# A change to a kernel

A Trainium2 kernel in raw Bass. Each change is traced through the code before it is run; then its result is given, and at the end why.

## The inputs

From the reference program:

~~~python
D_MODEL = 1024
BATCH = 1
SEQ = 512
DEPTH = 2
N_MIXERS = 2
N_SSD_LAYERS = (DEPTH + 1) // 2
N_HGRN_LAYERS = DEPTH // 2
SSD_EXPAND = 2
SSD_D_INNER = SSD_EXPAND * D_MODEL
SSD_HEAD_DIM = 64
SSD_N_HEADS = SSD_D_INNER // SSD_HEAD_DIM
SSD_N_GROUPS = 4
SSD_HEADS_PER_GROUP = SSD_N_HEADS // SSD_N_GROUPS
SSD_D_STATE = 128
SSD_CONV_WIDTH = 4
SSD_CHUNK = 128
SSD_BC_DIM = SSD_N_GROUPS * SSD_D_STATE
SSD_CONV_DIM = SSD_D_INNER + 2 * SSD_BC_DIM
SSD_IN_DIM = SSD_D_INNER + SSD_CONV_DIM + SSD_N_HEADS
HGRN_EXPAND = 128
HGRN_N_HEADS = D_MODEL // HGRN_EXPAND
HGRN_HEAD_V = D_MODEL // HGRN_N_HEADS
HGRN_CHUNK = 64
HGRN_IN_DIM = 4 * D_MODEL
D_FF = 4 * D_MODEL
PLE_DIM = 256
DEEPNORM_ALPHA = (2.0 * DEPTH) ** 0.25
DEEPNORM_BETA = (8.0 * DEPTH) ** -0.25
LN_EPS = 1e-5
RMS_EPS = 1e-5
DEPTH_2 = 1
N_MEM = 256
MIX_WIDTH = D_MODEL
MEM_HEADS = 4
MEM_WIDTH = MIX_WIDTH // 4
MEM_HEAD_DIM = MEM_WIDTH // MEM_HEADS
MAIN_WIDTH = MIX_WIDTH - MEM_WIDTH
MLA_HEADS = 12
def setup_inputs(seed=0):
    out = dict(first_inputs(seed))
    for name, value in second_inputs(seed + 1).items():
        if name != "x":
            out[name + "_2"] = value
    return out
def setup_inputs(seed=0):
    import zlib
    import numpy as np
    out = dict(_drawn_inputs(seed))
    spreads = {}
    factors = {'ssd_conv_b': 6.378,
     'ssd_d': 8.0,
     'ssd_norm_w': 8.0,
     'hgrn_norm_w': 8.0,
     'norm_g_l0_2': 8.0,
     'q_norm_g_l0_2': 8.0,
     'kv_norm_g_l0_2': 8.0,
     'mem_norm_g_l0_2': 8.0,
     'final_norm_g_2': 2.785}
    for name, (base, spread) in spreads.items():
        noise = np.random.default_rng([zlib.crc32(name.encode()), seed]).standard_normal(out[name].shape)
        drawn = base * np.exp(spread * noise) if base else spread * noise
        out[name] = __import__('jax').numpy.asarray(drawn.astype(out[name].dtype))
    for name, factor in factors.items():
        out[name] = (out[name] * factor).astype(out[name].dtype)
    return out
~~~

## The kernel

This version passes the check below. Parts that the changes do not touch are left out, as marked.

~~~python
from contextlib import ExitStack
import numpy as np
import concourse.bass as bass
from concourse import mybir
ALU = mybir.AluOpType
ACT = mybir.ActivationFunctionType
AX = mybir.AxisListType
F32 = mybir.dt.float32
I32 = mybir.dt.int32
F32R = mybir.dt.float32r
ds = bass.ds
P = 128
T = 512
NT = T // P
D = 1024
KD = D // P
HALF = 512
NHALF = D // HALF
DEPTH = 2
ALPHA = (2.0 * DEPTH) ** 0.25
LN_EPS = 1e-5
RMS_EPS = 1e-5
EPS = 1e-6
ARENA = 29920
DFF = 4 * D
KF = DFF // P
PLE = 256
KP = PLE // P
S_IN = 2 * D
S_HEADS, S_P, S_GROUPS, S_N = 32, 64, 4, 128
S_HPG = S_HEADS // S_GROUPS
# ... lines 32 to 37 left out
KS = S_IN // P
# ... lines 39 to 58 left out
B_G, B_B, B_SN, B_NG, B_MG, B_QG, B_KG, B_HG = 0, 32, 64, 80, 88, 96, 99, 101
B_ROWS = 102
# ... lines 61 to 81 left out
class Banks:
    def __init__(self):
        self.before = [0] * 8
        self.table = {}
    def stage(self, stage, uses, turns=1):
        per = [0] * 8
        for name, b in uses:
            self.table[stage, name] = (b, self.before[b] + per[b], b)
            per[b] += 1
        for name, b in uses:
            bank, first, _ = self.table[stage, name]
            self.table[stage, name] = (bank, first, per[bank])
        for b in range(8):
            self.before[b] += per[b] * turns
    def at(self, stage, name, i=0):
        bank, first, per = self.table[stage, name]
        return bank, first + i * per
def first_and_last(k, n):
    return {"start": k == 0, "stop": k == n - 1}
def build(nc, x, p, cst, par_a, par_b, w_ssd, w_dt, dt_bias, a_log, d_skip, w_ssd_out, w_hgrn, w_hgrn_out,
          ln_g, ln_b, w_mlp1, w_mlp2, w_gate, w_proj, mem, pos, w_mla, w_uq, w_ukv, w_mem, w_mla_out, fin_g, out):
    with ExitStack() as ctx:
# ... lines 104 to 111 left out
        rn = sb("rn", [P, NT, D])
        fT = sb("fT", [P, KD, T])
        fT_base = nc.sbuf_base - 4 * KD * T
# ... lines 115 to 118 left out
        col_b = sb("col_b", [P, B_ROWS])
        eps_h = sb("eps_h", [P, 1])
        pT = sb("pT", [P, DEPTH, KP, T])
# ... lines 122 to 125 left out
        arena = sb("arena", [P, ARENA])
        arena_base = nc.sbuf_base - 4 * ARENA
        psum = ctx.enter_context(nc.psum_tensor("psum", [P, 8, HALF], F32))
        tri = con[:, C_TRI:C_TRI + P]
        ones = con[:, C_ONE:C_ONE + P]
        at = [0]
        def carve(*shape):
            n = int(np.prod(shape))
            assert at[0] + n <= ARENA, (at[0], n)
            v = arena[:, at[0]:at[0] + n]
            at[0] += n
            if len(shape) == 2:
                v = v.rearrange("p (a b) -> p a b", a=shape[0])
# ... lines 139 to 160 stand in the diff
        da = carve(NT, S_HEADS)
        acs = carve(NT, S_HEADS)
        tot = carve(NT, S_HEADS)
# ... lines 164 to 188 stand in the diff
            return nc.alloc_sbuf_tensor_at(name, [P, *shape], F32R, offset=base)
        in_hi, in_lo = over("in_hi", fT_base, KD, T), over("in_lo", res_base, KD, T)
        bc_lo = over("bc_lo", gb_base, KD, 256)
# ... lines 192 to 197 stand in the diff
                return z_his[g % 2], z_lo
            first = {"bc": 2 * (g % 2), "x01": 1, "x23": 2 - 2 * (g % 2)}[unit]
# ... lines 200 to 203 left out
        w_hi, w_lo = part("w_hi", 17920, KD, HALF), part("w_lo", 22016, KD, HALF)
# ... lines 205 to 207 left out
        at[0] = 0
# ... lines 209 to 215 left out
        at[0] = 9728
# ... lines 217 to 230 left out
        at[0] = 0
# ... lines 232 to 241 left out
        at[0] = at_pre
# ... lines 243 to 250 left out
        at[0] = max(at[0], at_post)
# ... lines 252 to 266 left out
        units_begun = sem("units_begun")
        blocks_begun = sem("blocks_begun")
        high_made = sem("high_made")
        low_made = sem("low_made")
        input_high = sem("input_high")
        input_low = sem("input_low")
        bank_full = [sem(f"bank_full{b}") for b in range(8)]
        bank_free = [sem(f"bank_free{b}") for b in range(8)]
        con_in = sem("con_in")
        x_in = [sem(f"x_in{t}") for t in range(NT)]
        p_in = sem("p_in")
# ... lines 278 to 287 left out
        def sig(name):
            if name not in named:
                named[name] = sem(name)
            return named[name]
        banks = Banks()
# ... lines 293 to 307 stand in the diff
            banks.stage(stage, [(t, t) for t in range(NT)], NHALF)
        def mlp_banks(i):
            banks.stage(f"mlp{i}", [((kind, m), 4 * (u % 2) + m) for u, kind in enumerate(MLP_UNITS) for m in range(4)], QUARTERS)
            norm_banks(f"norm{i}1", 0)
# ... lines 312 to 319 stand in the diff
        banks.stage("hgrn", [(n, b) for n, b in (("q", 0), ("f", 1), ("vg0", 2), ("vg1", 3))]
# ... lines 321 to 346 left out
        out_banks("mla_out")
# ... lines 348 to 354 stand in the diff
            n_units += n
# ... lines 356 to 358 left out
        def slot_of(stage, n=0):
            return slots[(unit0[stage] + n) % 2]
        def as_k(s, cols=HALF):
            return s[:, 0:4096 // cols * cols].rearrange("p (k n) -> p k n", n=cols)
        LAND = 4 * 16
        def landed(pe, stage, n=0, i=0, per=0):
            u = unit0[stage] + n
            pe.wait_ge(units_landed[u % 2], LAND * (u // 2 + 1) + i * (LAND * (per // 2)))
        def wait_taken(eng, stage, name, i=0):
            b, n = banks.at(stage, name, i)
            eng.wait_ge(bank_free[b], n + 1)
        def wait_full(eng, stage, name, i=0):
            b, n = banks.at(stage, name, i)
            eng.wait_ge(bank_full[b], n + 1)
            return b
        def wait_filled_before(eng, stage, name, i=0):
# ... lines 375 to 377 left out
        def by_block(ap, t=NT):
            return ap.rearrange("p (t l) -> p t l", t=t)
        block = ctx.enter_context(nc.Block())
        @block.sync
        def _(sp):
            def slot_free(stage, n=0, i=0, per=0):
                u = unit0[stage] + n
# ... lines 385 to 392 stand in the diff
                    sp.sem_inc(sig("slot_given"), 1)
                elif u >= 2:
                    sp.wait_ge(units_begun, u + i * per)
                    sp.sem_inc(sig("slot_given"), 1)
                return slots[u % 2], units_landed[u % 2]
            def load(view, w, stage, n=0, i=0, per=0):
                s, done = slot_free(stage, n, i, per)
                nk = view[1]
                dst = s[:, 0:nk * view[2]].rearrange("p (k n) -> p k n", k=nk)
# ... lines 402 to 415 left out
            def load_bc(g):
                for n, c0 in enumerate((S_B, S_C)):
                    sp.dma_start(bc_w[:, :, n * P:(n + 1) * P], w3[:, :, c0 + g * S_N:c0 + (g + 1) * S_N]).then_inc(bc_in, 16)
# ... lines 419 to 423 left out
            for dst, src in ((dbias, dt_bias), (aneg, a_log), (dskip, d_skip)):
                sp.dma_start(dst, src.partition_broadcast(P)).then_inc(ssd_small_in, 16)
            sp.dma_start(s_par[0:A_ROWS, 0, :], par_a).then_inc(par_in, 16)
            sp.dma_start(s_par[0:B_ROWS, 1, :], par_b).then_inc(par_in, 16)
            load_half(0, 0, S_X)
# ... lines 429 to 436 stand in the diff
            for h in range(NHALF):
# ... lines 438 to 445 stand in the diff
            def load_mlp(i):
                def up(j, n, q):
                    load((P, KD, HALF), rows_cols(w_mlp1[i], 0, (q + j) * (2 * HALF) + n * HALF, HALF), f"mlp{i}", 4 * j + n, q, 4)
# ... lines 449 to 454 stand in the diff
                    down(1, q)
# ... lines 456 to 459 left out
            def load_ple(i):
# ... lines 461 to 463 left out
                dst = s[:, 0:KP * D].rearrange("p (k n) -> p k n", k=KP)
# ... lines 465 to 508 left out
        def _(pe):
            def claim(stage, name, i=0):
                b, n = banks.at(stage, name, i)
                if not isinstance(n, int) or n > 0:
                    pe.wait_ge(bank_free[b], n)
                return b
            def turn(b, cols, src, kp=P, mp=P):
                return pe.transpose(psum[0:mp, b, cols:cols + kp], src, con[0:kp, C_ID:C_ID + kp])
# ... lines 517 to 524 left out
            def norm_turns(stage, after):
                n = norms[0]
                norms[0] += 1
                for t in range(NT):
                    if after is not None:
                        after(t)
                    if t > 0:
                        turn_rows(stage, rn, t - 1, norm_ready, NT * n + t)
                return lambda: turn_rows(stage, rn, NT - 1, norm_ready, NT * (n + 1))
# ... lines 534 to 568 left out
            def decay_sums():
                pe.wait_ge(sig("da_ready"), 1)
                for name, left in (("acs", tri), ("tot", ones)):
                    b = claim("dt", name)
# ... lines 573 to 578 stand in the diff
                def feature_block(name, unit, hi_lo, col, waits):
# ... lines 580 to 601 left out
                def z_tile(t):
                    b = claim(stage, ("z", t))
                    tokens = slice(t * P, (t + 1) * P)
                    for k in range(KD):
# ... lines 606 to 609 left out
                        if t == 0 and k == 0:
                            m.then_inc(units_begun, 1)
# ... lines 612 to 614 left out
                    turn_dt()
# ... lines 616 to 628 stand in the diff
                    m = pe.matmul(psum[:, b, t * P:(t + 1) * P], BT[:, t * P:(t + 1) * P], CT[:, t * P:(t + 1) * P],
                                  start=True, stop=True)
                m.then_inc(bank_full[b], 1)
                b = claim(stage, "BT")
# ... lines 633 to 642 stand in the diff
                x_turn(2)
                spread_sums(6)
                z_tile(1)
                x_turn(3)
# ... lines 647 to 652 stand in the diff
                        pe.wait_ge(sig("xw_ready"), g * 4 + 4)
                    b = claim(stage, ("st", c))
                    pe.matmul(psum[:, b, :], Btok[:, c, :], xw[:, c, :], start=True, stop=True).then_inc(bank_full[b], 1)
# ... lines 656 to 672 left out
            def turn_p():
                pe.wait_ge(p_in, 16 * DEPTH)
                for i in range(DEPTH):
                    for k in range(KP):
                        b = claim("p_turn", ("p", i, k))
                        for t in range(NT):
                            m = turn(b, t * P, s_p[i][:, t, k * P:(k + 1) * P])
# ... lines 680 to 698 stand in the diff
                    landed(pe, stage, h * n_units_ + n)
                    w = as_k(slot_of(stage, h * n_units_ + n))
                    def tile(t, n=n, last=last, w=w):
                        b = t if n else claim(stage, t, h)
                        for k in range(KD):
                            m = pe.matmul(psum[:, b, :], left(n * KD + k, t), w[:, k, :],
                                          start=(n == 0 and k == 0), stop=(last and k == KD - 1))
                            if t == 0 and k == 0:
                                m.then_inc(units_begun, 1)
                        if last:
                            m.then_inc(bank_full[b], 1)
                    if last:
# ... lines 711 to 729 stand in the diff
                    if begins:
                        pe.wait_ge(low_made, first + (k + 1) + i * (per * KD))
                    if ready:
# ... lines 733 to 749 stand in the diff
                def up(n, q, cols=None, **part):
# ... lines 751 to 754 left out
                def down(h, q, **results):
                    times_parts(stage, 2 + h, lambda t, k: (hid_hi[:, k, t * P:(t + 1) * P], hid_lo[:, k, t * P:(t + 1) * P],
                                                            w_hi[:, k, :], w_lo[:, k, :]),
                                lambda t: (stage, (MLP_UNITS[2 + h], t), q), q, 4,
                                ready=None if h else lambda k: pe.wait_ge(sig("hidden_low"), (KF * i + k + 1) + q * KD), **results)
# ... lines 760 to 765 stand in the diff
# ... lines 766 to 1050 left out
        def _(act):
            def full(stage, name, i=0):
                return wait_full(act, stage, name, i)
            def turned_out(stage, t, gain=None, bias=None, name=lambda t, h: (t, h), half=0):
# ... lines 1055 to 1058 left out
                for c in range(4):
                    k = 4 * half + c
                    src, dst, g = psum[:, b, c * P:(c + 1) * P], fT[:, k, t * P:(t + 1) * P], col_b[:, gain + k:gain + k + 1]
# ... lines 1062 to 1101 left out
            act.activation(ecs, acs, ACT.Exp)
# ... lines 1103 to 1108 stand in the diff
                    act.drain()
                    b = full(stage, name)
                    act.activation(cv[:, n % 3, :], psum[:, b, :], ACT.Identity,
                                   scale=col_a[:, blk + A_CW + 3 * CONV_BLOCKS:blk + A_CW + 3 * CONV_BLOCKS + 1],
                                   bias=col_a[:, blk + A_CB:blk + A_CB + 1]).then_inc(sig("conv_begun"), 1)
# ... lines 1114 to 1116 left out
                def exp_diff(j):
# ... lines 1118 to 1124 left out
                    act.activation(Mh[:, j, :], Mh[:, j, :], ACT.Exp, scale=-1.0).then_inc(sig("exp_ready"), 1)
                def x_out(m):
                    b = full(stage, ("xt", m))
                    act.copy(xr[:, :, m * P:(m + 1) * P], by_block(psum[:, b, :])).then_inc(bank_free[b], 1)
                conv_start(0, "B", g + 16)
# ... lines 1130 to 1147 stand in the diff
                x_out(1)
# ... lines 1149 to 1157 left out
                for t in range(NT):
                    b = full(stage, ("z", t))
                    act.activation(zs[:, t, :], psum[:, b, :], ACT.Silu).then_inc(bank_free[b], 1)
# ... lines 1161 to 1185 stand in the diff
                u = part0[stage] + n
                for k in range(KD):
                    if follows:
                        act.wait_ge(blocks_begun, (u - 1) * KD + (k + 2) + i * (per * KD))
                    act.copy(w_hi[:, k, :], as_k(slot_of(stage, n))[:, k, :]).then_inc(high_made, 1)
# ... lines 1191 to 1195 left out
            def norm(stage=None, gain=None, bias=None, parts=False, meanwhile=None, before_last=None):
# ... lines 1197 to 1240 left out
            def ple(i):
                split_high(f"gate{i}", 1)
                for h in range(NHALF):
# ... lines 1244 to 1250 stand in the diff
                cols = slice(c * P, (c + 1 + (c == 2)) * P)
                act.copy(w_hi[:, :, cols], as_k(slot_of("hgrn", par))[:, :, cols]).then_inc(sig("cols_high"), 1)
# ... lines 1253 to 1278 left out
            def ends(par, h):
# ... lines 1280 to 1431 left out
        def _(dve):
            def full(stage, name, i=0):
                return wait_full(dve, stage, name, i)
# ... lines 1435 to 1457 left out
            def ssd_low(g, unit):
                hi, lo = ssd_parts(g, unit)
                raw = {"bc": bc_w, "x01": as_k(slots[0])[:, :, 0:256], "x23": as_k(slots[0])[:, :, 256:512],
                       "z": as_k(slots[1])}[unit]
                step = 1 if unit == "z" else 2
                for n in range(KD // step):
                    ks = slice(step * n, step * n + step)
                    dve.wait_ge(sig("ssd_high"), ssd_split(g, unit, n))
                    dve.tensor_tensor(lo[:, ks, :], raw[:, ks, :], hi[:, ks, :].bitcast(F32),
                                      ALU.subtract).then_inc(sig("ssd_low"), 1)
# ... lines 1468 to 1492 left out
            dve.tensor_tensor(decay_end, tot, acs, ALU.subtract).then_inc(sig("sums_ready"), 1)
            ssd_low(0, "x01")
# ... lines 1495 to 1500 stand in the diff
                    dve.wait_ge(sig("conv_begun"), g * 6 + (n + 1))
# ... lines 1502 to 1513 left out
                def x_dt(m):
                    wait_taken(dve, stage, ("xt", m))
                    dst = xdt[:, :, m * P:(m + 1) * P].rearrange("p t (h d) -> p t h d", h=2)
                    src = xr[:, :, m * P:(m + 1) * P].rearrange("p t (h d) -> p t h d", h=2)
                    h = g * S_HPG + 2 * m
                    dve.tensor_tensor(dst, src, dt_all[:, :, h:h + 2].unsqueeze(3)
                                      .broadcast_to([P, NT, 2, S_P]), ALU.mult).then_inc(sig("xdt_ready"), 1)
# ... lines 1521 to 1537 stand in the diff
                    ssd_low(g + 1, "bc")
# ... lines 1539 to 1545 left out
                for c in range(NT - 1):
# ... lines 1547 to 1551 left out
                    if c:
                        dve.tensor_tensor(prev[:, c, :], prev[:, c, :], psum[:, b, :], ALU.add).then_inc(bank_free[b], 1)
# ... lines 1554 to 1559 stand in the diff
                        dve.drain()
                    b = full(stage, ("yd", c))
                    dve.tensor_tensor(ybuf, psum[:, b, :], xr[:, c, :], ALU.add).then_inc(bank_free[b], 1)
                    if c:
# ... lines 1564 to 1567 left out
                        dve.drain()
# ... lines 1569 to 1603 stand in the diff
                    dve.bn_stats(st6[:, t, h, :], src[:, h * HALF:(h + 1) * HALF])
# ... lines 1605 to 1611 left out
            def norm(t, src, dst, eps, centred, gain=None):
# ... lines 1613 to 1623 left out
            def split_low(stage, n=0, i=0, per=0):
                first = (part0[stage] + n) * KD
                for k in range(KD):
                    dve.wait_ge(high_made, first + (k + 1) + i * (per * KD))
                    dve.tensor_tensor(w_lo[:, k, :], as_k(slot_of(stage, n))[:, k, :], w_hi[:, k, :].bitcast(F32),
                                      ALU.subtract).then_inc(low_made, 1)
# ... lines 1630 to 1634 left out
            def add_and_norm(add, meanwhile=None, before_last=None):
# ... lines 1636 to 1648 left out
                input_parts(NT - 1)
# ... lines 1650 to 1656 stand in the diff
                    dve.scalar_tensor_tensor(rn[:, t, cols], res[:, t, cols], ALPHA, psum[:, b, :], ALU.mult, ALU.add)\
                        .then_inc(bank_free[b], 1)
                for t in range(NT):
# ... lines 1660 to 1665 stand in the diff
                def hidden(n, q):
                    def low(c):
                        dve.wait_ge(sig("hidden_high"), (KF * i + 4 * n + c + 1) + q * KD)
                        dve.tensor_tensor(hid_lo[:, 4 * n + c, :], sq[:, c % 3, :], hid_hi[:, 4 * n + c, :].bitcast(F32),
                                          ALU.subtract).then_inc(sig("hidden_low"), 1)
# ... lines 1671 to 1678 left out
                def add(t, h, q):
# ... lines 1680 to 1702 left out
                add_and_norm(lambda t: add(t, 1, q),
                             before_last=lambda: split_low(f"gate{i}"))
            def ple(i):
                split_low(f"gate{i}", 1)
                dve.wait_ge(res_ready, NT * (2 * i + 2))
                for t in range(NT):
                    for h in range(NHALF):
                        cols = slice(h * HALF, (h + 1) * HALF)
                        b = full(f"proj{i}", (h, t))
                        wait_taken(dve, f"gate{i}", (h, t))
# ... lines 1713 to 1719 stand in the diff
                dve.wait_ge(sig("cols_high"), h * 3 + (c + 1))
                cols = slice(c * P, (c + 1 + (c == 2)) * P)
                dve.tensor_tensor(w_lo[:, :, cols], as_k(slot_of("hgrn", par))[:, :, cols], w_hi[:, :, cols].bitcast(F32),
                                  ALU.subtract).then_inc(sig("cols_low"), 1)
# ... lines 1724 to 1743 left out
            def from_middle(par, h, n):
                half = 64 >> n
# ... lines 1746 to 2102 left out
~~~

## The check

Each version is built for the chip and then run in the instruction-level simulator with its race detector on. The run must end, and the outputs must be finite and agree with the reference within bounds. A version can fail by a data race, a semaphore race, a deadlock, NaN or inf, wrong values, a read of memory that it has not written, or a refusal by the build. The simulator fills memory that was never written with NaN and refuses most reads of bytes that still belong to an earlier tile. The race detector takes semaphore waits and drains, with what follows from them, as order. Queue order serves between TensorE's matmuls and transposes, except in the row-tile case below; on another engine it does not order a compute instruction's write after an earlier compute instruction's read, whatever the distance. It also counts as data races, when nothing orders them, two engines on one PSUM bank and 32-partition quadrant, reads included; two matmuls from different row tiles of one tiling mode into one bank and quadrant; and two Pool instructions in which different Q7 cores both read or both write the same 16 partitions, the cores being counted from each operand's start partition. A wait on an engine's compute instruction covers its earlier compute instructions. Most reads of SBUF or PSUM bytes last written under another tensor's name are refused, padding included.

## Change 1, to the kernel above

~~~diff
--- before.py
+++ after.py
@@ -139,22 +139,24 @@
             if len(shape) == 3:
                 v = v.rearrange("p (a b c) -> p a b c", a=shape[0], b=shape[1])
             return v
-        s_par = carve(2, P)
-        at[0] = 0
+        xdt = carve(NT, HALF)
+        xw = carve(NT, HALF)
+        xr = carve(NT, HALF)
+        zs = carve(NT, HALF)
+        prev = carve(NT - 1, HALF)
+        yT_b = carve(KD, T)
+        yT_a = carve(KD, T)
+        assert at[0] == 17920
+        ring_first = at[0]
+        at[0] += 3 * KD * 256
+        cv = carve(3, T)
         BT = carve(T)
+        assert at[0] == 26112
         CT = carve(T)
         Btok = carve(NT, P)
         CBm = carve(NT, P)
-        cv = carve(3, T)
-        xr = carve(NT, HALF)
-        xdt = carve(NT, HALF)
-        xw = carve(NT, HALF)
-        Mh = carve(S_HPG, T)
-        zs = carve(NT, HALF)
-        prev = carve(NT - 1, HALF)
         ybuf = carve(HALF)
         yoff = carve(HALF)
-        y_hi = carve(2, S_IN)
         small = carve(5, S_HEADS)
         dbias, aneg, dskip, dtmp, _ = [small[:, n, :] for n in range(5)]
         dt_all = carve(NT, S_HEADS)
@@ -164,25 +166,18 @@
         decay_end = carve(NT, S_HEADS)
         ecs = carve(NT, S_HEADS)
         edec = carve(NT, S_HEADS)
+        ssq = carve(S_GROUPS, NT)
+        srs = carve(2, S_GROUPS, NT)
         sp1, sp2 = [zs[:, 1, n * P:(n + 1) * P].rearrange("p (t h) -> p t h", t=NT) for n in range(2)]
-        ssq = carve(NT, S_GROUPS)
-        srs = carve(2, NT * S_GROUPS)
-        ring_first = at[0]
-        at[0] += 3 * KD * 256
-        assert at[0] <= ARENA, at[0]
         wdt = xw[:].rearrange("p t d -> p (t d)")[:, 0:KD * P].rearrange("p (k n) -> p k n", k=KD)
-        xw_first, xdt_first = 3584 + 2 * 2048, 3584 + 2048
+        xdt_first, xw_first = 0, 2048
         dtT = zs[:, 0, :]
-        s_p = [arena[:, ring_first + i * NT * PLE:ring_first + (i + 1) * NT * PLE].rearrange("p (t n) -> p t n", t=NT)
+        s_par = prev[:, 0, 0:2 * P].rearrange("p (a n) -> p a n", a=2)
+        s_p = [arena[:, 26112 + i * NT * PLE:26112 + (i + 1) * NT * PLE].rearrange("p (t n) -> p t n", t=NT)
                for i in range(DEPTH)]
-        y_lo = rn[:].rearrange("p t d -> p (t d)").rearrange("p (t d) -> p t d", t=2)
-        ys = [y_lo[:, 0, :], y_lo[:, 1, :], y_hi[:, 0, :], y_hi[:, 1, :]]
+        Mh = rn[:].rearrange("p t d -> p (t d)").rearrange("p (j l) -> p j l", j=S_HPG)
         bc_w = gb[:].rearrange("p a b -> p (a b)").rearrange("p (k n) -> p k n", k=KD)
         x_rows = rn
-        yT = [Mh[:].rearrange("p a b -> p (a b)")[:, 0:KS * P].rearrange("p (k l) -> p k l", k=KS),
-              Mh[:].rearrange("p a b -> p (a b)")[:, KS * P:2 * KS * P].rearrange("p (k l) -> p k l", k=KS),
-              arena[:, 0:2048].rearrange("p (k l) -> p k l", k=KS),
-              arena[:, 3584:3584 + 2048].rearrange("p (k l) -> p k l", k=KS)]
         def part(name, first, *shape):
             return nc.alloc_sbuf_tensor_at(name, [P, *shape], F32R, offset=arena_base + 4 * first)
         def over(name, base, *shape):
@@ -192,6 +187,8 @@
         x_lo, z_lo = over("x_lo", slots_base, KD, HALF), over("z_lo", slots_base + 4 * 4096, KD, HALF)
         rings = [part(f"ring{n}", ring_first + n * KD * 256, KD, 256) for n in range(3)]
         z_his = [part(f"z_hi{n}", ring_first + n * KD * 256, KD, HALF) for n in range(2)]
+        yT_hi = [over("yT_hi_a", fT_base, KD, T), part("yT_hi_b", 0, KD, T)]
+        yT_lo = [part("yT_lo_a", 13824, KD, T), part("yT_lo_b", 9728, KD, T)]
         wdt_hi, wdt_lo = part("wdt_hi", xdt_first, KD, P), part("wdt_lo", xw_first, KD, P)
         def ssd_parts(g, unit):
             if unit == "z":
@@ -293,15 +290,14 @@
         banks.stage("start", [("par", 0), ("par_b", 1)] + [(("x", t, h), 2 + (2 * t + h) % 4) for t in range(NT) for h in range(2)])
         banks.stage("dt", [("dt", 4), ("dtt", 5), ("acs", 6), ("tot", 7)])
         for g in range(S_GROUPS):
-            banks.stage(f"ssd{g}", [("B", 0), ("C", 1), (("acs", 0), 4), (("acs", 1), 5), (("x", 0), 2), (("acs", 2), 6),
-                                    (("acs", 3), 7), (("x", 1), 3), ("CB", 4), ("BT", 5), (("x", 2), 0), (("xt", 0), 6),
-                                    (("acs", 4), 7), (("x", 3), 1), (("xt", 1), 4), (("acs", 5), 5), (("z", 0), 2),
-                                    (("xt", 2), 6), (("acs", 6), 7), (("z", 1), 3), (("xt", 3), 4), (("acs", 7), 5),
-                                    (("z", 2), 0), (("z", 3), 1), (("st", 0), 6), (("st", 1), 7), (("st", 2), 4),
-                                    (("yd", 0), 5), (("yd", 1), 6), (("yo", 1), 7), (("yd", 2), 2), (("yo", 2), 4),
-                                    (("yd", 3), 3), (("yo", 3), 5)])
-        banks.stage("p_turn", [(("p", i, k), 2 * i + k) for i in range(DEPTH) for k in range(KP)])
-        banks.stage("yT", [((t, g), 4 + g) for t in range(NT) for g in range(S_GROUPS)])
+            last = g == S_GROUPS - 1
+            banks.stage(f"ssd{g}", [("B", 0), ("C", 1)] + [(("yt", c), 4 + c) for c in range(NT) if g]
+                        + [(("x", 0), 2), (("acs", 0), 4), (("acs", 1), 5), (("x", 1), 3), (("acs", 2), 6), (("acs", 3), 7),
+                           (("x", 2), 0), ("CB", 4), ("BT", 5), (("xt", 0), 6), (("x", 3), 1), (("acs", 4), 7),
+                           (("xt", 1), 4), (("acs", 5), 5), (("z", 0), 2), (("xt", 2), 6), (("acs", 6), 7), (("z", 1), 3),
+                           (("xt", 3), 4), (("acs", 7), 5), (("z", 2), 0), (("z", 3), 1), (("st", 0), 6), (("st", 1), 7),
+                           (("st", 2), 4), (("yd", 0), 5), (("yd", 1), 6), (("yo", 1), 7), (("yd", 2), 2), (("yo", 2), 4),
+                           (("yd", 3), 3), (("yo", 3), 0 if last else 1)])
         def norm_banks(stage, first=4):
             banks.stage(stage, [((t, h), first + (2 * t + h) % 4) for t in range(NT) for h in range(2)])
         def out_banks(stage):
@@ -312,8 +308,10 @@
         def ple_banks(i):
             banks.stage(f"gate{i}", [((h, t), (4, 0)[h] + t) for h in range(NHALF) for t in range(NT)])
             banks.stage(f"proj{i}", [((h, t), (4, 0)[h] + t) for t in range(NT) for h in range(NHALF)])
-        out_banks("ssd_out")
+        banks.stage("ssd_out", [((0, t), b) for t, b in enumerate((1, 5, 6, 7))] + [(("yt", c), (4, 2, 3, 4)[c]) for c in range(NT)]
+                    + [((1, t), b) for t, b in enumerate((0, 2, 3, 1))])
         norm_banks("norm00")
+        banks.stage("p_turn", [(("p", i, k), 4 + 2 * i + k) for i in range(DEPTH) for k in range(KP)])
         mlp_banks(0)
         ple_banks(0)
         norm_banks("turn0")
@@ -348,7 +346,7 @@
         order = [("ssd", 2 * S_GROUPS), ("ssd_out", 4), ("mlp0", 4 * QUARTERS), ("gate0", 2), ("proj0", 1), ("hgrn", H_HEADS),
                  ("hgrn_out", 2), ("mlp1", 4 * QUARTERS), ("gate1", 2), ("proj1", 1), ("mem", 1), ("cq", 1), ("ckv", 1), ("qm", 1),
                  ("mgate", 2), ("uq", 1), ("ukv", 1), ("mla_out", 2)]
-        in_parts = ("mlp0", "gate0", "hgrn_out", "mlp1", "gate1")
+        in_parts = ("ssd_out", "mlp0", "gate0", "hgrn_out", "mlp1", "gate1")
         unit0, part0, split_units, n_units = {}, {}, [], 0
         for name, n in order:
             unit0[name] = n_units
@@ -385,8 +383,6 @@
                 if stage in in_parts and u - 2 in split_units:
                     sp.wait_ge(low_made, (split_units.index(u - 2) + 1) * KD + i * (per * KD))
                     sp.sem_inc(sig("slot_given"), 1)
-                elif stage == "mlp0" and n == 1:
-                    wait_full(sp, "ssd_out", NT - 1, NHALF - 1)
                 elif stage == "hgrn_out" or stage == "hgrn" and per:
                     head = n if stage == "hgrn" else H_HEADS + n
                     sp.wait_ge(sig("cols_low"), 3 * (head - 1) + i * (3 * per))
@@ -429,8 +425,9 @@
             load_half(0, 1, S_Z)
             sp.dma_start(con[:, C_MASK:], cst[:, C_MASK:]).then_inc(sig("masks_in"), 16)
             for g in range(1, S_GROUPS):
+                sp.wait_ge(units_begun, 2 * g - 1)
+                load_bc(g)
                 sp.wait_ge(units_begun, 2 * g)
-                load_bc(g)
                 load_half(g, 0, S_X)
                 sp.wait_ge(units_begun, 2 * g + 1)
                 load_half(g, 1, S_Z)
@@ -438,8 +435,6 @@
                 for n in range(2):
                     load((P, KD, HALF), rows_cols(w_ssd_out, n * D, h * HALF, HALF), "ssd_out", 2 * h + n)
                     if h == n == 0:
-                        for i in range(DEPTH):
-                            sp.dma_start(s_p[i], p[i].rearrange("(t p) n -> p t n", p=P)).then_inc(p_in, 16)
                         sp.wait_ge(sig("inputs_used"), 1)
                         for t in range(NT):
                             sp.dma_start(res[:, t, :], x[t * P:(t + 1) * P, :]).then_inc(x_in[t], 16)
@@ -449,6 +444,9 @@
                 def down(h, q):
                     load((P, KD, HALF), rows_cols(w_mlp2[i], q * D, h * HALF, HALF), f"mlp{i}", 2 + h, q, 4)
                 up(0, 0, 0)
+                if i == 0:
+                    for j in range(DEPTH):
+                        sp.dma_start(s_p[j], p[j].rearrange("(t p) n -> p t n", p=P)).then_inc(p_in, 16)
                 up(0, 1, 0)
                 with sp.Fori(0, QUARTERS - 1) as q:
                     down(0, q)
@@ -573,6 +571,13 @@
                     for t in range(NT):
                         m = pe.matmul(psum[:, b, t * S_HEADS:(t + 1) * S_HEADS], left, da[:, t, :], start=True, stop=True)
                     m.then_inc(bank_full[b], 1)
+            def y_turn(stage, g):
+                for c in range(NT):
+                    pe.wait_ge(sig("y_normed"), g * NT + c + 1)
+                    b = claim(stage, ("yt", c))
+                    for k in range(4):
+                        m = turn(b, k * P, xr[:, c, k * P:(k + 1) * P])
+                    m.then_inc(bank_full[b], 1)
             def ssd_group(g):
                 stage = f"ssd{g}"
                 bc_part, x01, x23, z_part = [ssd_parts(g, unit) for unit in ("bc", "x01", "x23", "z")]
@@ -616,13 +621,17 @@
                 feature_block("C", "bc", bc_part, P, False)
                 if g == 0:
                     decay_sums()
+                else:
+                    y_turn(stage, g - 1)
+                feature_block(("x", 0), "x01", x01, 0, True)
+                if g == 0:
                     pe.wait_ge(sig("sums_ready"), 1)
                 spread_sums(0)
                 spread_sums(1)
-                feature_block(("x", 0), "x01", x01, 0, True)
+                feature_block(("x", 1), "x01", x01, P, False)
                 spread_sums(2)
                 spread_sums(3)
-                feature_block(("x", 1), "x01", x01, P, False)
+                feature_block(("x", 2), "x23", x23, 0, True)
                 pe.wait_ge(sig("conv_silu"), g * 6 + 2)
                 b = claim(stage, "CB")
                 for t in range(NT):
@@ -633,10 +642,9 @@
                 for t in range(NT):
                     m = turn(b, t * P, BT[:, t * P:(t + 1) * P])
                 m.then_inc(bank_full[b], 1)
-                feature_block(("x", 2), "x23", x23, 0, True)
                 x_turn(0)
+                feature_block(("x", 3), "x23", x23, P, False)
                 spread_sums(4)
-                feature_block(("x", 3), "x23", x23, P, False)
                 x_turn(1)
                 spread_sums(5)
                 z_tile(0)
@@ -647,6 +655,9 @@
                 spread_sums(7)
                 z_tile(2)
                 z_tile(3)
+                if g == S_GROUPS - 1:
+                    wait_taken(pe, stage, ("z", NT - 1))
+                    pe.sem_inc(sig("inputs_used"), 1)
                 wait_taken(pe, stage, "BT")
                 for c in range(NT - 1):
                     if c == 0:
@@ -680,19 +691,6 @@
                         m.then_inc(bank_full[b], 1)
             for g in range(S_GROUPS):
                 ssd_group(g)
-            wait_taken(pe, f"ssd{S_GROUPS - 1}", ("z", NT - 1))
-            pe.sem_inc(sig("inputs_used"), 1)
-            turn_p()
-            for t in range(NT):
-                pe.wait_ge(sig("y_normed"), t + 1)
-                for g in range(S_GROUPS):
-                    b = claim("yT", (t, g))
-                    for c in range(4):
-                        m = turn(b, c * P, ys[t][:, (4 * g + c) * P:(4 * g + c + 1) * P])
-                    m.then_inc(bank_full[b], 1)
-            for t in range(NT):
-                for g in range(S_GROUPS):
-                    wait_taken(pe, "yT", (t, g))
             def times_out(stage, left, n_units_, h, static=False):
                 for n in range(n_units_):
                     last = n == n_units_ - 1
@@ -711,19 +709,13 @@
                         return tile
                     for t in range(NT):
                         tile(t)
-            def out_and_norm(stage, norm, left, n_units_):
-                tile = times_out(stage, left, n_units_, 0)
-                for t in range(NT):
-                    tile(t)
-                return norm_turns(norm, times_out(stage, left, n_units_, 1))
-            last_turn = out_and_norm("ssd_out", "norm00", lambda k, t: yT[t][:, k, :], 2)
             inputs_split = [0]
             def next_input():
                 before = NT * inputs_split[0]
                 inputs_split[0] += 1
                 return lambda n: pe.wait_ge(input_low, before + n)
             def times_parts(stage, n, operands, use, i=0, per=0, cs=range(4), begins=True, ends=True, ready=None,
-                            cols=None):
+                            cols=None, opens=True, closes=True):
                 first = (part0[stage] + n) * KD
                 bank = {}
                 for k in range(KD):
@@ -733,17 +725,29 @@
                         ready(k)
                     for c in cs:
                         if k == 0:
-                            bank[c] = claim(*use(c)) if cols is None or begins else banks.at(*use(c))[0]
+                            bank[c] = claim(*use(c)) if opens and (cols is None or begins) else banks.at(*use(c))[0]
                         still_hi, still_lo, moving_hi, moving_lo = operands(c, k)
                         for n_pass, (a, m_) in enumerate(((still_hi, moving_hi), (still_hi, moving_lo), (still_lo, moving_hi))):
-                            m = pe.matmul(psum[:, bank[c], cols or slice(0, HALF)], a, m_, start=k == 0 and n_pass == 0,
-                                          stop=k == KD - 1 and n_pass == 2)
+                            m = pe.matmul(psum[:, bank[c], cols or slice(0, HALF)], a, m_, start=opens and k == 0 and n_pass == 0,
+                                          stop=closes and k == KD - 1 and n_pass == 2)
                             if c == cs[0] and n_pass == 0 and (begins if k == 0 else ends):
                                 m.then_inc(blocks_begun, 1)
                             if c == cs[0] and n_pass == 1 and k == 0 and begins:
                                 m.then_inc(units_begun, 1)
-                        if k == KD - 1 and (cols is None or ends):
+                        if closes and k == KD - 1 and (cols is None or ends):
                             m.then_inc(bank_full[bank[c]], 1)
+            def ssd_out(n, **results):
+                h, part_ = n // 2, n % 2
+                times_parts("ssd_out", n, lambda t, k: (yT_hi[part_][:, k, t * P:(t + 1) * P], yT_lo[part_][:, k, t * P:(t + 1) * P],
+                                                        w_hi[:, k, :], w_lo[:, k, :]),
+                            lambda t: ("ssd_out", (h, t)), opens=part_ == 0, closes=part_ == 1,
+                            ready=None if h else lambda k: pe.wait_ge(sig("yT_low"), part_ * KD + k + 1), **results)
+            for t in range(NT):
+                ssd_out(0, cs=(t,), begins=t == 0, ends=t == NT - 1)
+            y_turn("ssd_out", S_GROUPS - 1)
+            ssd_out(1)
+            ssd_out(2)
+            last_turn = norm_turns("norm00", lambda t: ssd_out(3, cs=(t,), begins=t == 0, ends=t == NT - 1))
             def mlp(i, last_turn):
                 stage = f"mlp{i}"
                 input_ready = next_input()
@@ -760,6 +764,8 @@
                 input_ready(2)
                 up(0, 0, slice(0, T // 2), ends=False)
                 last_turn()
+                if i == 0:
+                    turn_p()
                 input_ready(NT)
                 up(0, 0, slice(T // 2, T), begins=False)
                 with pe.Fori(0, QUARTERS - 1) as q:
@@ -1103,6 +1109,17 @@
             act.activation(edec, tot, ACT.Exp).then_inc(sig("decays"), 1)
             wait_taken(act, "start", "par")
             wait_taken(act, "start", "par_b")
+            def y_out(stage, g, c):
+                b = full(stage, ("yt", c))
+                dst = (yT_a, yT_b)[g // 2][:, 4 * (g % 2):4 * (g % 2) + 4, c * P:(c + 1) * P]
+                act.copy(dst, by_block(psum[:, b, :])).then_inc(bank_free[b], 1)
+            def out_high(n, k):
+                if k == 0:
+                    landed(act, "ssd_out", n)
+                if n:
+                    act.wait_ge(blocks_begun, (n - 1) * KD + (k + 2))
+                row = B_SN + (n % 2) * KD + k
+                act.mul(w_hi[:, k, :], as_k(slot_of("ssd_out", n))[:, k, :], col_b[:, row:row + 1]).then_inc(high_made, 1)
             def ssd_group(g):
                 stage = f"ssd{g}"
                 def conv_start(n, name, blk):
@@ -1130,18 +1147,21 @@
                 conv_start(1, "C", g + 20)
                 silu(0, "B", BT)
                 silu(1, "C", CT)
+                if g:
+                    for c in (0, 2):
+                        y_out(stage, g - 1, c)
+                conv_start(2, ("x", 0), 4 * g)
                 exp_diff(0)
                 exp_diff(1)
-                conv_start(2, ("x", 0), 4 * g)
+                conv_start(3, ("x", 1), 4 * g + 1)
                 exp_diff(2)
                 exp_diff(3)
-                conv_start(3, ("x", 1), 4 * g + 1)
                 silu(2, ("x", 0), cv[:, 2, :])
                 silu(3, ("x", 1), cv[:, 0, :])
                 ssd_high(g, "z")
+                conv_start(4, ("x", 2), 4 * g + 2)
                 b = full(stage, "BT")
                 act.copy(Btok, by_block(psum[:, b, :])).then_inc(bank_free[b], 1)
-                conv_start(4, ("x", 2), 4 * g + 2)
                 x_out(0)
                 silu(4, ("x", 2), cv[:, 1, :])
                 conv_start(5, ("x", 3), 4 * g + 3)
@@ -1161,25 +1181,31 @@
                 if g + 1 < S_GROUPS:
                     ssd_high(g + 1, "x01")
                     ssd_high(g + 1, "x23")
+                else:
+                    for k in range(KD):
+                        out_high(0, k)
+                        act.copy(yT_hi[0][:, k, :], yT_a[:, k, :]).then_inc(sig("yT_high"), 1)
                 for c in range(NT):
                     act.wait_ge(sig("y_gated"), g * NT + (c + 1))
-                    act.activation(zs[:, c, :], ys[c][:, g * HALF:(g + 1) * HALF], ACT.Square,
-                                   accum_out=ssq[:, c, g:g + 1]).then_inc(sig("ssq_ready"), 1)
+                    act.activation(zs[:, c, :], xr[:, c, :], ACT.Square, accum_out=ssq[:, g, c:c + 1]).then_inc(sig("ssq_ready"), 1)
+                act.wait_ge(sig("sms_ready"), g + 1)
+                act.activation(srs[:, 1, g, :], srs[:, 0, g, :], ACT.Sqrt).then_inc(sig("srs_ready"), 1)
             for g in range(S_GROUPS):
                 ssd_group(g)
-            act.wait_ge(sig("sms_ready"), 1)
-            act.activation(srs[:, 1, :], srs[:, 0, :], ACT.Sqrt).then_inc(sig("srs_ready"), 1)
-            for i in range(DEPTH):
-                for k in range(KP):
-                    b = full("p_turn", ("p", i, k))
-                    act.copy(pT[:, i, k, :], psum[:, b, :]).then_inc(bank_free[b], 1)
-            for t in range(NT):
-                for g in (0, 2):
-                    b = full("yT", (t, g))
-                    for c in range(4):
-                        k = 4 * g + c
-                        m = act.mul(yT[t][:, k, :], psum[:, b, c * P:(c + 1) * P], col_b[:, B_SN + k:B_SN + k + 1])
-                    m.then_inc(bank_free[b], 1)
+            full(f"ssd{S_GROUPS - 1}", ("yd", NT - 1))
+            for k in range(4):
+                act.copy(yT_hi[1][:, k, :], yT_b[:, k, :]).then_inc(sig("yT_high"), 1)
+            def y_out_high(c):
+                b = full("ssd_out", ("yt", c))
+                act.copy(yT_hi[1][:, 4:8, c * P:(c + 1) * P], by_block(psum[:, b, :])).then_inc(sig("yT_high"), 1)
+            for k in range(KD - 1):
+                out_high(1, k)
+            for c in range(NT):
+                y_out_high(c)
+            out_high(1, KD - 1)
+            for n in (2, 3):
+                for k in range(KD):
+                    out_high(n, k)
             norms = [0]
             def split_high(stage, n=0, i=0, per=0, follows=True):
                 landed(act, stage, n, i, per)
@@ -1244,7 +1270,11 @@
                     for t in range(NT):
                         b = full(f"gate{i}", (h, t))
                         act.activation(sg[:, t, h * HALF:(h + 1) * HALF], psum[:, b, :], ACT.Sigmoid).then_inc(bank_free[b], 1)
-            norm("norm00", B_G, B_B, parts=True, meanwhile=lambda: split_high("mlp0", follows=False))
+            norm("norm00", B_G, B_B, parts=True, before_last=lambda: split_high("mlp0"))
+            for i in range(DEPTH):
+                for k in range(KP):
+                    b = full("p_turn", ("p", i, k))
+                    act.copy(pT[:, i, k, :], psum[:, b, :]).then_inc(bank_free[b], 1)
             mlp(0)
             ple(0)
             def split_cols_high(par, c):
@@ -1495,6 +1525,19 @@
             ssd_low(0, "x23")
             def by_head(ap, nh):
                 return ap.rearrange("p (h d) -> p h d", h=nh)
+            def y_out(stage, g, c):
+                b = full(stage, ("yt", c))
+                dst = (yT_a, yT_b)[g // 2][:, 4 * (g % 2):4 * (g % 2) + 4, c * P:(c + 1) * P]
+                dve.tensor_copy(dst, by_block(psum[:, b, :])).then_inc(bank_free[b], 1)
+            def out_low(n, k):
+                row = B_SN + (n % 2) * KD + k
+                dve.wait_ge(high_made, n * KD + k + 1)
+                dve.scalar_tensor_tensor(w_lo[:, k, :], as_k(slot_of("ssd_out", n))[:, k, :], col_b[:, row:row + 1],
+                                         w_hi[:, k, :].bitcast(F32), ALU.mult, ALU.subtract).then_inc(low_made, 1)
+            def yT_parts(half, k):
+                dve.wait_ge(sig("yT_high"), half * KD + k + 1)
+                dve.tensor_tensor(yT_lo[half][:, k, :], (yT_a, yT_b)[half][:, k, :], yT_hi[half][:, k, :].bitcast(F32),
+                                  ALU.subtract).then_inc(sig("yT_low"), 1)
             def ssd_group(g):
                 stage = f"ssd{g}"
                 def taps(n, name, blk):
@@ -1521,17 +1564,20 @@
                 heads = slice(g * S_HPG, (g + 1) * S_HPG)
                 taps(0, "B", g + 16)
                 taps(1, "C", g + 20)
+                if g:
+                    for c in (1, 3):
+                        y_out(stage, g - 1, c)
                 taps(2, ("x", 0), 4 * g)
                 taps(3, ("x", 1), 4 * g + 1)
+                ssd_low(g, "z")
+                taps(4, ("x", 2), 4 * g + 2)
                 b = full(stage, "CB")
                 dve.tensor_tensor(CBm, by_block(psum[:, b, :]), tri.unsqueeze(1).broadcast_to([P, NT, P]), ALU.mult)\
                     .then_inc(bank_free[b], 1)
                 dve.drain()
+                x_dt(0)
                 for j in range(4):
                     weights(j)
-                ssd_low(g, "z")
-                taps(4, ("x", 2), 4 * g + 2)
-                x_dt(0)
                 taps(5, ("x", 3), 4 * g + 3)
                 x_dt(1)
                 if g + 1 < S_GROUPS:
@@ -1554,6 +1600,10 @@
                     else:
                         dve.tensor_copy(prev[:, c, :], psum[:, b, :]).then_inc(bank_free[b], 1)
                     dve.drain()
+                if g == S_GROUPS - 1:
+                    for k in range(KD):
+                        out_low(0, k)
+                        yT_parts(0, k)
                 dve.wait_ge(sig("xD_ready"), g * 4 + 4)
                 for c in range(NT):
                     if c:
@@ -1569,35 +1619,34 @@
                         dve.tensor_tensor(ybuf, ybuf, yoff, ALU.add)
                     dve.drain()
                     wait_taken(dve, stage, ("z", c))
-                    dve.tensor_tensor(ys[c][:, g * HALF:(g + 1) * HALF], ybuf, zs[:, c, :], ALU.mult).then_inc(sig("y_gated"), 1)
+                    dve.tensor_tensor(xr[:, c, :], ybuf, zs[:, c, :], ALU.mult).then_inc(sig("y_gated"), 1)
+                dve.wait_ge(sig("ssq_ready"), NT * (g + 1))
+                dve.tensor_scalar(srs[:, 0, g, :], ssq[:, g, :], 1.0 / HALF, RMS_EPS, ALU.mult, ALU.add).then_inc(sig("sms_ready"), 1)
                 if g + 1 < S_GROUPS:
                     ssd_low(g + 1, "x01")
+                dve.wait_ge(sig("srs_ready"), g + 1)
+                dve.reciprocal(srs[:, 0, g, :], srs[:, 1, g, :])
+                dve.drain()
+                for c in range(NT):
+                    dve.tensor_scalar(xr[:, c, :], xr[:, c, :], srs[:, 0, g, c:c + 1], None, ALU.mult).then_inc(sig("y_normed"), 1)
+                if g + 1 < S_GROUPS:
                     ssd_low(g + 1, "x23")
             for g in range(S_GROUPS):
                 ssd_group(g)
-            dve.wait_ge(sig("ssq_ready"), NT * S_GROUPS)
-            dve.tensor_scalar(srs[:, 0, :], ssq[:].rearrange("p t g -> p (t g)"), 1.0 / HALF, RMS_EPS, ALU.mult, ALU.add)\
-                .then_inc(sig("sms_ready"), 1)
-            dve.wait_ge(sig("srs_ready"), 1)
-            dve.reciprocal(srs[:, 0, :], srs[:, 1, :])
+            for k in range(4):
+                yT_parts(1, k)
+            for k in range(KD - 1):
+                out_low(1, k)
+            for c in range(NT):
+                b = banks.at("ssd_out", ("yt", c))[0]
+                dve.wait_ge(sig("yT_high"), KD + 4 + c + 1)
+                m = dve.tensor_tensor(yT_lo[1][:, 4:8, c * P:(c + 1) * P], by_block(psum[:, b, :]),
+                                      yT_hi[1][:, 4:8, c * P:(c + 1) * P].bitcast(F32), ALU.subtract).then_inc(bank_free[b], 1)
             dve.drain()
-            def y_turned(t):
-                for g in (1, 3):
-                    b = full("yT", (t, g))
-                    for c in range(4):
-                        k = 4 * g + c
-                        m = dve.tensor_scalar(yT[t][:, k, :], psum[:, b, c * P:(c + 1) * P], col_b[:, B_SN + k:B_SN + k + 1],
-                                              None, ALU.mult)
-                    m.then_inc(bank_free[b], 1)
-            for t in range(NT):
-                for g in range(S_GROUPS):
-                    n = t * S_GROUPS + g
-                    m = dve.tensor_scalar(ys[t][:, g * HALF:(g + 1) * HALF], ys[t][:, g * HALF:(g + 1) * HALF],
-                                          srs[:, 0, n:n + 1], None, ALU.mult)
-                m.then_inc(sig("y_normed"), 1)
-                if t:
-                    y_turned(t - 1)
-            y_turned(NT - 1)
+            dve.sem_inc(sig("yT_low"), 4)
+            out_low(1, KD - 1)
+            for k in range(KD):
+                out_low(2, k)
             norms = [0]
             def stats(src, t, eps, centred):
                 for h in range(2):
@@ -1650,7 +1699,7 @@
                 norms[0] += 1
                 inputs_split[0] += 1
             def mixer_and_norm(out_stage, meanwhile=None, name=lambda h, t: (t, h),
-                               before_last=None):
+                               before_last=None, between=None):
                 def add(t, h=1):
                     b = full(out_stage, *name(h, t))
                     cols = slice(h * HALF, (h + 1) * HALF)
@@ -1660,6 +1709,8 @@
                     if out_stage == "ssd_out":
                         dve.wait_ge(x_in[t], 32)
                     add(t, 0)
+                if between:
+                    between()
                 add_and_norm(add, meanwhile, before_last)
             def mlp(i):
                 stage = f"mlp{i}"
@@ -1713,7 +1764,11 @@
                         dve.tensor_tensor(sg[:, t, cols], sg[:, t, cols], psum[:, b, :], ALU.mult).then_inc(bank_free[b], 1)
                     dve.drain()
                     dve.tensor_tensor(res[:, t, :], res[:, t, :], sg[:, t, :], ALU.add).then_inc(sig(f"ple_done{i}"), 1)
-            mixer_and_norm("ssd_out", lambda: split_low("mlp0"))
+            def last_out_low():
+                for k in range(KD):
+                    out_low(3, k)
+            mixer_and_norm("ssd_out", name=lambda h, t: ((h, t), 0), between=last_out_low,
+                           before_last=lambda: split_low("mlp0"))
             mlp(0)
             ple(0)
             def split_cols_low(par, h, c):
~~~

### Trace

1. Hunks in order.
- Arena: new carve order; `Mh` moves onto `rn`, `s_par` onto `prev`, `s_p` to 26112; `ys`, `y_hi`, old `yT` go; `yT_a`, `yT_b` are new.
- Split views `yT_hi`, `yT_lo`.
- Banks: ssd order, `yt` uses, `ssd_out` and `p_turn` tables.
- `in_parts` gains `ssd_out`; the special `mlp0` slot wait goes.
- Sync: `load_bc` earlier; `s_p` loads later.
- PE: `y_turn`, feature-block order, `inputs_used`, `opens`/`closes`, `ssd_out`, `turn_p` moved.
- ACT: `y_out`, `out_high`, `yT_high`, per-group Sqrt.
- DVE: `y_out`, `out_low`, `yT_parts`, per-group normalisation, `between`, `before_last`.

2. Arena in words: xdt 0, xw 2048, xr 4096, zs 6144, prev 8192, yT_b 9728, yT_a 13824, rings 17920, cv 24064, BT 25600, CT 26112, Btok 26624, CBm 27136, ybuf 27648, yoff 28160, small 28672. Small is 160, then seven arrays of 128 reach 29728, ssq 29744, srs 29776. The limit is 29920, so 144 words (576 bytes) remain. Both asserts (17920, 26112) hold.

3. Do the `ssd_out` weight parts trample live data? `w_hi` is 17920..22016 (rings 0 and 1), `w_lo` 22016..26112 (ring 2, cv, BT). ACT writes `w_hi` after `full` of all four z tiles. PE is then past every ring 0/1 read of group 3. DVE writes `w_lo` after `full` of `("st", c)`; PE issues those after the z tiles, x turns and BT turns. Ring 2, cv and BT are dead, and the drains after each state cover DVE's own accesses.

4. `yT_hi[0]` lies over `fT`, where `in_hi` was; z full closes its last read. `yT_hi[1]` is words 0..4096, xdt and xw; ACT waits `full(ssd3, ("yd", 3))`, and the xw readers are earlier matmuls. `yT_lo` is in place over `yT_a` and `yT_b`: DVE waits `yT_high` for block k, reads k under the arena name and overwrites k. Blocks 4 to 7 of `yT_lo[1]` come straight from PSUM. No read crosses names.

5. Is `xr` safe as the y buffer? DVE gates into xr, ACT squares it, DVE waits `ssq_ready` 4(g+1), writes `srs[0, g]`, waits `srs_ready` g+1, takes the reciprocal, drains and scales. PE's `y_turn` waits `y_normed` 4(g-1)+c+1 of the previous group. The next write of xr is ACT's `x_out(0)` after `full` of `xt 0`, which PE issues after `y_turn`. Closed.

6. `Mh` over `rn` is 8*512 = 4096 words, equal to 4*1024. The x rows were transposed before the first spread sum. DVE's first `rn` write after the ssd groups follows `full` of `ssd_out`, later than the last `yd` matmul. `s_par` in prev is read by the start transposes, long before the first state copy.

7. Per-bank order in an ssd group: bank 4: yt0, acs0, CB, xt1, xt3, st2, yo2. Bank 5: yt1, acs1, BT, acs5, acs7, yd0. Bank 6: yt2, acs2, xt0, xt2, st0, yd1. Bank 7: yt3, acs3, acs4, acs6, st1, yo1. Bank 0: B, x2, z2; bank 1: C, x3, z3, with yo3 on 1, or on 0 in the last group. PE's calls follow this order. ACT frees yt 0 and 2, DVE yt 1 and 3.

8. Does the reordering lock up? PE: x0, acs0, acs1, x1, acs2, acs3, x2, CB, BT, xt0, x3. ACT: conv x0, exp 0/1, conv x1, exp 2/3, silus, z high, conv x2, Btok, x_out 0. DVE: taps 2, 3, z low, taps 4, CB, `x_dt(0)`. Each consumer finds its producer earlier; `xt1` on bank 4 needs CB freed, which DVE does before waiting on xt0. No cycle.

9. `load_bc(g)` now waits `units_begun` 2g-1: for g = 1, value 1, the x unit of group 0. With two counts per group, as the slot numbering uses, an x matmul has completed and B and C are before it. The incrementing line in `feature_block` is left out.

10. Block counts. `ssd_out(0, cs=(0,))` gives one `blocks_begun` at k = 0, and t = 3 gives seven for k = 1..7; total 8. `out_high(1, 0)` waits 2, `out_high(1, 6)` waits 8, `out_high(1, 7)` waits 9, which is `ssd_out(1)` at k = 0, whose `low_made` need is 9. ACT does the four `y_out_high` before `out_high(1, 7)`, as PE does `y_turn` before `ssd_out(1)`. For yt3, bank 4 needs yt0 freed; DVE frees it after `out_low(1, 0..6)`, none of which waits past block 8. Closed.

11. `yT_low` is 8 + 4, then drain and +4, making 16; PE asks 9..16. The drain puts all four token slices before the increment.

12. Unit 2: `out_low(2, 7)` needs block 17, the first matmul of `ssd_out(2)`, c = 0 on bank 0 after yo3. Only c = 3 on bank 1 needs DVE's `add(0, 0)`, which comes after `out_low(2, 7)`. The increment precedes that claim. Unit 3: `out_low(3, 7)` needs block 25, issued at t = 0. The accumulating halves keep banks 1, 5, 6, 7, and the turns use 4, 2, 3.

13. MLP entry: `split_high("mlp0")` k = 7 waits 33. PE's first `up` matmul is c = 0, bank 0, freed by `add(0, 1)`; c = 1 on bank 1 waits `add(3, 1)`. Even if DVE splits before that add, block 33 has begun. The bodies of the norm helpers are left out.

14. Do the new input parts meet `yT_lo[1]` while `ssd_out(3)` still reads it? Their addresses are left out. A [KD, T] view at the same base would touch token block t only after that tile's matmuls, so nothing printed shows a conflict.

15. `s_p` at 26112..28160 covers CT, Btok, CBm, ybuf. Its load follows `up(0, 0, 0)`, whose slot wait is `low_made` 24; ssd work is over by then. `turn_p` uses banks 4..7 after norm00, matching the table, while `up` holds 0..3. ACT drains them before `mlp(0)`.

16. Mathematics: units 0 and 2 scale rows B_SN+0..7, units 1 and 3 rows 8..15, matching groups 0/1 and 2/3. `out_low` is w*g minus high. Operands suit their engines.

17. Removing the `mlp0` branch adds one `slot_given` increment; no waiter is printed. Later callers of `out_and_norm`, if any, are left out too.

18. No fault follows from the printed lines. The riskiest new access is `w_lo` written over cv and BT during group 3; `full` on `("st", c)` closes it. The forecast is a pass, with the unseen norm helpers and input-part placement as the remaining risk.

Verdict before the run: it passes the check (chance of passing: 77 in 100).

### Result

The version passed the check. It also gave the right result on a Trainium2 chip.

## Why change 1 passed

A near version deadlocked:

~~~text
DeadlockException: Deadlock detected!
simulate(): machine quiescent with 31 timeline(s) still parked — deadlock:
  core 0 I-11910: parked on SemWait { wait: SyncWait { sync_type: semaphore, id: 104, ant_name: Some("high_made"), wait_mode: sem_ge_imm, wait_value: Some(16), wait_reg: None }, receive_overhead_ns: 7 }
  core 0 I-14566: parked on SemWait { wait: SyncWait { sync_type: semaphore, id: 134, ant_name: Some("norm_ready"), wait_mode: sem_ge_imm, wait_value: Some(1), wait_reg: None }, receive_overhead_ns: 35 }
[cut]
~~~

From that version to this one:

~~~diff
--- before.py
+++ after.py
@@ -1199,8 +1199,9 @@
                 b = full("ssd_out", ("yt", c))
                 act.copy(yT_hi[1][:, 4:8, c * P:(c + 1) * P], by_block(psum[:, b, :])).then_inc(sig("yT_high"), 1)
-            for k in range(KD):
+            for k in range(KD - 1):
                 out_high(1, k)
             for c in range(NT):
                 y_out_high(c)
+            out_high(1, KD - 1)
             for n in (2, 3):
                 for k in range(KD):
@@ -1635,5 +1636,5 @@
             for k in range(4):
                 yT_parts(1, k)
-            for k in range(KD):
+            for k in range(KD - 1):
                 out_low(1, k)
             for c in range(NT):
@@ -1644,4 +1645,5 @@
             dve.drain()
             dve.sem_inc(sig("yT_low"), 4)
+            out_low(1, KD - 1)
             for k in range(KD):
                 out_low(2, k)
~~~

The easiest place to break is unit 1 of `ssd_out`, where three engines wait on one another around bank 4. `out_high(1, 7)` waits `blocks_begun` 0 * 8 + 9 = 9, the first matmul of `ssd_out(1)`. PE reaches it only after `y_turn("ssd_out", S_GROUPS - 1)`. There `("yt", 3)` reuses bank 4, so it claims the bank only once `("yt", 0)` is freed. DVE frees it with the subtract that first waits `yT_high` 8 + 4 + 0 + 1 = 13, which ACT's `y_out_high(0)` raises.

In the near version ACT ran all eight `out_high(1, k)` before `y_out_high`, and DVE ran all eight `out_low(1, k)` before that subtract. ACT then waits for block 9, PE for bank 4, and DVE in `out_low(1, 7)` for `high_made` 1 * 8 + 7 + 1 = 16, exactly the parked wait printed. The `norm_ready` 1 wait is likely work further down; the message is cut.

Stopping both loops at `KD - 1` and putting `out_high(1, KD - 1)` and `out_low(1, KD - 1)` afterwards opens the cycle. Both moves matter by the code: with ACT's alone, DVE would still wait for 16 before freeing bank 4 (not run). The rule is the code's own semaphore counts and bank table.

The trace in hindsight. The forecast was right. Step 10 decided it: it gives the waits 8 and 9, puts ACT's four `y_out_high` before `out_high(1, 7)`, and has DVE free `("yt", 0)` after `out_low(1, 0..6)`. That is the cycle the near version closed. Step 18 named `w_lo` over cv and BT as the riskiest access; that access is sound, but the near run shows the order in step 10 was tighter.

Steps 6, 9, 13, 14 and 17 rested partly on left-out lines: the start transposes, the increment in `feature_block`, the norm helpers, the placement of the input parts and the waiters on `slot_given`. The passing run settles those doubts for this version in the simulator, and the chip run gave the right result.

To carry over. When a split loop waits on blocks of the next matmul unit and PSUM turns stand before that unit, compare the last trip's count with the block PE can reach before the reused bank is freed. Check this on both the engine that makes the high part and the one that makes the low part.
